# A change to a kernel

A Trainium2 kernel in Tile for eight cores. Each change is traced through the code before it is run; then its result is given, and at the end why.

## The inputs

From the reference program:

~~~python
D_MODEL = 1024
BATCH = 1
SEQ = 256
DEPTH = 4
CTX_LEN = 256
GRID_W = 64
N_MIXERS = 3
N_HEADS = 16
HEAD_DIM = D_MODEL // N_HEADS
ATTN_SCALE = HEAD_DIM ** -0.5
WIN_ROWS_MAX = 8
WIN_COLS = 16
RPB_ROWS = 2 * WIN_ROWS_MAX - 1
RPB_COLS = 2 * WIN_COLS - 1
CONF_KERNEL = 31
SHORT_KERNEL = 3
D_FF = 4 * D_MODEL
N_MOD = 6
EPS = 1e-6
N_NA = (DEPTH + 2) // 3
N_CONF = (DEPTH + 1) // 3
N_SC = DEPTH // 3
kernel_name = "hybrid_na_conformer_shortconv_dit"
_first_inputs = setup_float32
_narrow_inputs = setup_float32
~~~

The reference program's inputs, by name, type and shape, before any split over the cores:

~~~text
x: bfloat16 [1, 256, 1024]
c: bfloat16 [1, 1024]
ctx: bfloat16 [1, 256, 1024]
c_ctx: bfloat16 [1024]
mod_w: bfloat16 [4, 1024, 6144]
mod_b: bfloat16 [4, 6144]
norm1_g: bfloat16 [4, 1024]
norm2_g: bfloat16 [4, 1024]
mlp_w1: bfloat16 [4, 1024, 4096]
mlp_w2: bfloat16 [4, 4096, 1024]
na_wqkv: bfloat16 [2, 1024, 3072]
na_wo: bfloat16 [2, 1024, 1024]
na_rpb: bfloat16 [2, 16, 15, 31]
cv_w1: bfloat16 [1, 1024, 2048]
cv_b1: bfloat16 [1, 2048]
cv_dw: bfloat16 [1, 31, 1024]
cv_dwb: bfloat16 [1, 1024]
cv_ln_g: bfloat16 [1, 1024]
cv_ln_b: bfloat16 [1, 1024]
cv_w2: bfloat16 [1, 1024, 1024]
cv_b2: bfloat16 [1, 1024]
sc_win: bfloat16 [1, 1024, 3072]
sc_conv: bfloat16 [1, 3, 1024]
sc_wout: bfloat16 [1, 1024, 1024]
final_g: bfloat16 [1024]
~~~

## The kernel

This version passes the check below. Parts that the changes do not touch are left out, as marked.

~~~python
import dataclasses
import ml_dtypes
import numpy as np
import concourse.bass as bass
from concourse import mybir
BF = mybir.dt.bfloat16
F32 = mybir.dt.float32
ALU = mybir.AluOpType
ACT = mybir.ActivationFunctionType
AX = mybir.AxisListType
T = 128
KIND = 256
EPS = 1e-6
FILL = 0.8
NEG = -1e30
LAT, CTX = 0, 1
CORES = ("core_a", "core_b", "hbm")
def input_shard_spec():
    ax = CORES
    return {
        "norm2_g": (None, ax),
        "mlp_w1": (None, None, ax),
# ... lines 23 to 52 left out
    def __init__(self, us, hot=True):
        self.us, self.hot = us, hot
class On:
    def __init__(self, *aps, hot=True):
        self.aps, self.hot = aps, hot
class Clock:
    HOP = 0.12
    def __init__(self):
        self.free = dict.fromkeys(("tensor", "vector", "scalar", "gpsimd", "dma"), 0.0)
        self.ready = {}
    @staticmethod
    def key(ap):
        return ap.tensor.name
    def when(self, aps):
        return max([self.ready.get(self.key(a), 0.0) for a in aps], default=0.0)
    def cost(self, eng, method, out, ins):
        n = int(np.prod(out.shape[1:]))
        if eng == "tensor":
            slow = 4 if ins[0].dtype == F32 else 1
            return max(0.03, n * slow * 0.000513)
        n = max([n] + [int(np.prod(a.shape[1:])) for a in ins])
        if eng == "scalar":
            return 0.12 + n / 1400
        if eng == "gpsimd":
            return 0.1 + n / 450
        fast = method in ("tensor_scalar", "tensor_copy")
        return 0.07 + n / (1400 if fast else 960)
    def run(self, eng, method, out, ins, extra):
        t = max(self.free[eng], self.when(ins) + self.HOP if ins else 0.0)
        t += self.cost(eng, method, out, ins)
        self.free[eng] = t
        for o in (out, *extra):
            self.ready[self.key(o)] = t
    def transfer(self, dst, src):
        t = max(self.free["gpsimd"], self.when([src]) + self.HOP)
        self.free["gpsimd"] = t + 0.04
        n = int(np.prod(src.shape[1:])) * (2 if src.dtype == F32 else 1) * src.shape[0] / 128
        if n > 600:
            n /= 8
        self.free["dma"] = max(t + 0.4, self.free["dma"]) + n * 0.0057
        self.ready[self.key(dst)] = self.free["dma"] + 0.35
class Engine:
    def __init__(self, eng, name, clock):
        self.eng, self.name, self.clock = eng, name, clock
    def __getattr__(self, method):
        call = getattr(self.eng, method)
        if method in ("dma_start", "partition_id", "preload_act_table_set"):
            return call
        def issue(*args, **kw):
            aps = [a for a in args if isinstance(a, bass.AP)]
            extra = [kw["accum_out"]] if "accum_out" in kw else []
            ins = aps[1:] + [a for k, a in kw.items() if isinstance(a, bass.AP) and k != "accum_out"]
            self.clock.run(self.name, method, aps[0], ins, extra)
            return call(*args, **kw)
        return issue
class Engines:
    def __init__(self, nc, clock):
        self.nc = nc
        for name in ("tensor", "vector", "scalar", "gpsimd"):
            setattr(self, name, Engine(getattr(nc, name), name, clock))
    def __getattr__(self, name):
        return getattr(self.nc, name)
class Kern:
    def __init__(self, tc, ins, outs):
        self.clock = Clock()
        self.tc, self.nc, self.ins, self.out = tc, Engines(tc.nc, self.clock), ins, outs[0]
        self.uid = 0
    def mm(self, shape=(128, 512), dt=F32):
        return self.pmm.tile(list(shape), dt, tag="mm", name="mm")
    def sm(self, shape, dt=F32):
        return self.psm.tile(list(shape), dt, tag="sm", name="sm")
    def wk(self, shape, dt, tag, bufs=2):
        return self.work.tile(list(shape), dt, tag=tag, name=tag, bufs=bufs)
    def next_sem(self):
        s = self.cc.sems[self.uid]
        self.uid += 1
        return s
    def send(self, pairs):
        sem, total = self.next_sem(), 0
        pairs = [(d if isinstance(d, bass.AP) else d[:], src, pat) for d, src, pat in pairs]
        for dst, src, pat in pairs:
            self.clock.transfer(dst, src)
            kw = {"rearrange": pat[1]} if pat[0] == "a2a" else {"repeat": pat[1]}
            total += self.cc.remote_dma_broadcast_einops(dst, src, remote_sem=sem, **kw)
        return sem, total, [d for d, _, _ in pairs]
    def arrive(self, sent):
        sem, total, dsts = sent
        self.cc.wait_inc(sem, total, acquire=dsts, expected_ns=2500)
    def paced(self, inst, depth):
        q = self.loads
        if depth and len(q) >= depth:
            self.tc.add_manual_dep(
                inst.ins, q[-depth].ins.name,
                mybir.DependencyInfo(mybir.DependencyClass.Sync, mybir.DependencyReason.DATA),
                reason="load pacing")
        q.append(inst)
    def load_weights(self):
        nc, ins, W = self.nc, self.ins, self.wpool
        pid = self.pid_s
        own = bass.ds(pid * 128, 128)
        self.loads, depth = [], 0
        def ld(out, in_):
            self.paced(nc.sync.dma_start(out=out, in_=in_), depth)
        def mod(l):
            n, first = (4, 2048) if l == 0 else (6, 0)
            t = self.mpool.tile([128, 8, 768], BF, tag="modw", name="modw")
            for a in range(0, n, 2):
                cols = bass.ds(pid * (128 * n) + (first + a * 128), 256)
                for b in range(2):
                    ld(
                        out=t[:, 4 * b:4 * b + 4, a * 128:(a + 2) * 128],
                        in_=ins["mod_w"][l, b * 512:(b + 1) * 512, cols].rearrange("(k p) c -> p k c", p=128))
            self.modw[l] = t
        def strided(src, nb, name):
            t = W.tile([128, 8, nb, 128], BF, name=name, tag="win", bufs=3)
            for k in range(8):
                ld(
                    out=t[:, k], in_=src[k * 128:(k + 1) * 128, :].rearrange("p (j c) -> p j c", j=nb)[:, :, own])
            return t
        def plain(src, kt, n, name, parts=2):
            t = W.tile([128, kt, n], BF, name=name, tag=name[:2], bufs=4 if n == 128 else 3)
            s = src.rearrange("(k p) c -> p k c", p=128)
            st = kt // parts
            for a in range(parts):
                ld(out=t[:, a * st:(a + 1) * st], in_=s[:, a * st:(a + 1) * st])
            return t
        def mlp(l):
            self.w1[l] = plain(ins["mlp_w1"][l], 8, 512, f"w1_{l}", 4)
            self.w2[l] = plain(ins["mlp_w2"][l], 4, 1024, f"w2_{l}", 4)
        self.modw, self.w1, self.w2, self.wqkv, self.wo = {}, {}, {}, {}, {}
        t = W.tile([128, 8, 512], BF, name="modw_first", tag="w1", bufs=3)
        self.modw["first"] = t
# ... lines 185 to 187 left out
        self.xin = W.tile([128, 2, 2, 1024], BF, name="xin", tag="w1", bufs=3)
        for kind, src in ((CTX, ins["ctx"]), (LAT, ins["x"])):
            for a in range(2):
                ld(out=self.xin[:, kind, a], in_=src[0, a * 128:(a + 1) * 128, :])
        depth = 4
        self.wqkv[0] = strided(ins["na_wqkv"][0], 3, "wqkv0")
        self.clock.ready[t[:].tensor.name] = 4.2
        self.clock.ready[self.xin[:].tensor.name] = 6.5
        self.clock.ready[self.wqkv[0][:].tensor.name] = 10.5
        self.wide = {k: W.tile([128, 8, 3, 128], BF, name=f"wide{k}", tag="win", bufs=3) for k in (CTX, LAT)}
        self.xT = W.tile([128, 2, 8, KIND], BF, name="xT", tag="w2", bufs=3)
        self.wlow = W.tile([128, 8, 512], BF, name="wlow", tag="w2", bufs=3)
        for t in (*self.wide.values(), self.xT, self.wlow):
            nc.gpsimd.memset(t[:].rearrange("p a b c -> p (a b c)" if len(t.shape) == 4 else "p a b -> p (a b)")[:, 0:1], 0.0)
        self.load_rpb(0)
        mod(0)
# ... lines 204 to 218 left out
        mod(3)
        self.wqkv[1] = strided(ins["na_wqkv"][1], 3, "wqkv1")
        self.wo[1] = plain(ins["na_wo"][1], 8, 128, "wo1")
        mlp(3)
    def load_small(self):
        nc, ins, C = self.nc, self.ins, self.cpool
        cf = C.tile([128, 320], BF, name="constb")
        table = nc.inline_tensor(_consts(), "consts")
        cond = C.tile([16, 128], BF, name="cond")
        rows = C.tile([N_EARLY - 16, 128], BF, name="rows")
# ... lines 229 to 234 left out
        nc.scalar.dma_start(out=rows[R_N2 - 16:R_N2 - 12, :], in_=ins["norm2_g"][:, :])
        pid = nc.gpsimd.partition_id()
        b0 = ins["mod_b"][0]
        nc.sync.dma_start(out=rows[R_MODB0 - 16:R_MODB0 - 14, :],
                          in_=b0[bass.ds(self.pid_s * 256, 256)].rearrange("(m c) -> m c", c=128))
        nc.gpsimd.dma_start(out=rows[R_MODB0 - 14:R_MODB0 - 10, :],
                            in_=b0[bass.ds(pid * 512 + 2048, 512)].rearrange("(m c) -> m c", c=128))
        self.cf, self.cond, self.rows0 = cf, cond, rows
    def load_rpb(self, sl):
        nc, ins = self.nc, self.ins
        b = self.cpool.tile([128, 7, 64], BF, name=f"rpb{sl}")
        for h in range(2):
            base = ins["na_rpb"][sl, h]
            ap = dataclasses.replace(base, offset=base.offset + 4 * 31 + 15 - 63, ap=[[1, 64], [31, 7], [1, 64]])
            nc.sync.dma_start(out=b[h * 64:(h + 1) * 64], in_=ap)
        self.bias[sl] = b
    def load_late(self):
        nc, ins, C = self.nc, self.ins, self.cpool
        rows = C.tile([N_ROWS - N_EARLY, 128], BF, name="rows1")
        def put(r, n, src):
            nc.sync.dma_start(out=rows[r - N_EARLY:r - N_EARLY + n, :], in_=src)
        pid = self.pid_s
        put(R_FG, 1, ins["final_g"][:].rearrange("(r c) -> r c", r=1))
# ... lines 258 to 268 left out
    def prepare(self):
        nc, C = self.nc, self.cpool
        cf, rows, xin = self.cf, self.rows0, self.xin[:].rearrange("p s t (k c) -> p s t k c", k=8)
        self.identb = cf[:, 0:128]
        self.flip = cf[:, 128:256]
        self.maskf = cf[:, 256:320]
        self.onesb = C.tile([128, 1], BF, name="onesb")
        nc.vector.memset(self.onesb[:], 1.0)
        self.onesf = C.tile([128, 1], F32, name="onesf")
        nc.vector.memset(self.onesf[:], 1.0)
        self.eps = C.tile([128, 1], F32, name="eps")
        nc.vector.memset(self.eps[:], EPS)
        self.avg8 = C.tile([8, 128], F32, name="avg8")
        nc.vector.memset(self.avg8[:], 1.0 / 1024.0)
        self.avg8b = C.tile([8, 128], BF, name="avg8b")
        nc.vector.memset(self.avg8b[:], 1.0 / 1024.0)
        self.pc = C.tile([128, N_ROWS], F32, name="pc")
        ps = self.sm([128, 16], BF)
        nc.tensor.transpose(ps[:], self.cond[:], self.identb[0:16, 0:16])
        craw = self.pc[:, R_C:R_C + 16]
        nc.vector.tensor_copy(craw, ps[:])
        th = C.tile([128, 16], F32, name="cth")
        nc.vector.tensor_scalar(th[:], craw, -80.0, None, ALU.max)
        nc.scalar.activation(th[:], th[:], ACT.Exp, scale=-1.0)
        nc.vector.tensor_scalar(th[:], th[:], 1.0, None, ALU.add)
        nc.vector.reciprocal(th[:], th[:])
        nc.vector.tensor_tensor(th[:], craw, th[:], ALU.mult)
        self.cs = C.tile([128, 2, 16], BF, name="cs")
        nc.vector.tensor_copy(self.cs[:, 0], th[:])
        nc.vector.tensor_tensor(self.cs[:, 1], th[:], self.cs[:, 0], ALU.subtract)
        w = self.modw["first"]
        cs = self.cs[:].rearrange("p e (s k) -> p (e s) k", s=2)
        ps = self.sm([128, 2, 4])
        snd = C.tile([128, 2, 2], F32, name="modfirst")
        for m in range(2):
            for k in range(8):
                nc.tensor.matmul(ps[:, m, :], w[:, k, m * 128:(m + 1) * 128], cs[:, :, k], start=k == 0, stop=k == 7)
        pr = self.sm([128, N_EARLY - 16], BF)
        nc.tensor.transpose(pr[:], rows[:], self.identb[0:N_EARLY - 16, 0:N_EARLY - 16])
        nc.vector.tensor_copy(self.pc[:, 16:N_EARLY], pr[:])
        for m in range(2):
            nc.vector.tensor_scalar(snd[:, m], ps[:, m, 0:2], self.pc[:, R_MODB0 + m:R_MODB0 + m + 1], None, ALU.add)
        for m in range(2):
            nc.vector.tensor_tensor(snd[:, m], ps[:, m, 2:4], snd[:, m], ALU.add)
        sent = self.send([(self.modfirst, snd[:].rearrange("p m s -> p (m s)"), ("ag", "R p f -> S p R f"))])
        self.x = {}
        self.ss = C.tile([128, 4], F32, name="ss")
        self.rb = C.tile([128, 2, 4], BF, name="rb")
        self.R0 = {}
        for g in (2, 3, 0, 1):
            sq = self.wk([128, 8, T], BF, f"big{g}", 1)
            nc.scalar.activation(sq[:], xin[:, g // 2, g % 2], ACT.Square, accum_out=self.ss[:, g:g + 1])
        for g in (2, 3, 0, 1):
            px = self.mm([128, 8, 128], BF)
            for k in range(8):
                nc.tensor.transpose(px[:, k], xin[:, g // 2, g % 2, k], self.identb)
            dst = self.xT[:, g // 2, :, g % 2 * T:(g % 2 + 1) * T]
            if g < 2:
                nc.scalar.copy(dst, px[:])
            else:
                nc.vector.tensor_copy(dst, px[:])
        self.arrive(sent)
        v = self.modfirst[:].rearrange("p r (m s) -> p (r m) s", s=2)
        self.gsall = C.tile([128, 8, 2], F32, name="gsall")
        self.shall = C.tile([128, 8, 2], BF, name="shall")
        nc.vector.scalar_tensor_tensor(self.gsall[:], v[:, 8:16], 1.0,
                                       self.pc[:, R_N1F:R_N1F + 8, None].to_broadcast([128, 8, 2]), ALU.add, ALU.mult)
        nc.vector.tensor_copy(self.shall[:], v[:, 0:8])
    def first_rms(self, kind):
        nc = self.nc
        ss, rb = self.ss, self.rb
        c = slice(2 * kind, 2 * kind + 2)
        lg = self.cpool.tile([128, 2], F32, name=f"ssl{kind}")
        nc.scalar.activation(lg[:], ss[:, c], ACT.Ln, scale=1.0 / 1024.0, bias=self.eps[:])
        nc.scalar.activation(ss[:, c], lg[:], ACT.Exp, scale=-0.5)
        nc.vector.tensor_copy(rb[:, 0, c], ss[:, c])
        nc.vector.tensor_tensor(rb[:, 1, c], ss[:, c], rb[:, 0, c], ALU.subtract)
        pr = self.sm([128, 2, T])
        for t in range(2):
            for e in range(2):
                nc.tensor.matmul(pr[:, t], rb[:, e, 2 * kind + t:2 * kind + t + 1].to_broadcast([128, 128]),
                                 self.identb, start=e == 0, stop=e == 1)
        R = self.R0[kind] = self.cpool.tile([128, 2, T], F32, name=f"R0{kind}")
        nc.scalar.copy(R[:, :, 0:T], pr[:])
    def first_qkv(self, kind):
        nc = self.nc
        w, wide, low = self.wqkv[0], self.wide[kind], self.wlow
        loq = kind == LAT
        xt = self.xT[:, kind]
        j0, lows = (0, {0: 0, 1: 1}) if loq else (1, {1: 2})
        def scale(k):
            g = self.gsall[:, k, kind:kind + 1]
            if loq:
                nc.scalar.activation(wide[:, k], w[:, k], ACT.Copy, scale=g)
            else:
                nc.vector.tensor_scalar(wide[:, k], w[:, k], g, None, ALU.mult)
        def cut(k):
            g = self.gsall[:, k, kind:kind + 1]
            a = min(lows.values())
            dst = low[:, k, a * 128:(a + len(lows)) * 128].rearrange("p (j c) -> p j c", c=128)
            src = slice(j0, j0 + len(lows))
            nc.vector.scalar_tensor_tensor(dst, w[:, k, src], g, wide[:, k, src], ALU.mult, ALU.subtract)
        if not loq:
            scale(0)
            for k in range(8):
                if k < 7:
                    scale(k + 1)
                cut(k)
        else:
            for k in range(8):
                scale(k)
            for k in range(8):
                cut(k)
        order = (2, 1, 0) if loq else (1, 2, 0)
        ps = {j: self.mm() for j in order} if not loq else {}
        def part(j, k, low_):
            lhs = low[:, k, lows[j] * 128:lows[j] * 128 + 128] if low_ else wide[:, k, j]
            nc.tensor.matmul(ps[j][:, 0:KIND], lhs, xt[:, k], start=k == 0 and not low_,
                             stop=k == 7 and low_ == (j in lows))
        if not loq:
            for k in range(8):
                for j in order:
                    part(j, k, False)
                    if j in lows:
                        part(j, k, True)
            pb = self.sm([128, 3, 2])
            for j in range(3):
                for k in range(8):
                    nc.tensor.matmul(pb[:, j], w[:, k, j], self.shall[:, k], start=k == 0, stop=k == 7)
            self.bias0 = self.cpool.tile([128, 3, 2], F32, name="bias0")
            nc.scalar.copy(self.bias0[:], pb[:])
        self.first_rms(kind)
        for j in order:
            if loq:
                ps[j] = self.mm()
                for e in range(1 + (j in lows)):
                    for k in range(8):
                        part(j, k, e == 1)
            yield 0.0
            t = self.wk([128, 2, T + 2], F32, "f2", 5)
            nc.vector.tensor_tensor(t[:, :, 0:T], ps[j][:, 0:KIND].rearrange("p (a t) -> p a t", a=2),
                                    self.R0[kind][:, :, 0:T], ALU.mult)
            b = self.bias0[:, j, kind:kind + 1]
            tv = t[:, :, 0:T]
            if j == 1:
                nc.scalar.activation(self.kTf[:, kind].rearrange("p (a t) -> p a t", a=2), tv, ACT.Identity, bias=b)
                if kind == CTX:
                    nc.vector.tensor_scalar(self.kT[:, kind].rearrange("p (a t) -> p a t", a=2), tv, b, None, ALU.add)
            elif j == 2:
                vt = self.wk([128, 2, T], BF, f"vw{kind}", 1)
                nc.scalar.activation(vt[:], tv, ACT.Identity, bias=b)
            else:
                q = self.qbdf if loq else self.qbd
                for h in range(2):
                    p = slice(h * 64, h * 64 + 64)
                    src = tv[p].rearrange("p a (r c) -> p a r c", r=2)
                    dst = q[p, :, h, :].rearrange("p (a r) c -> p a r c", a=2)
                    if h:
                        nc.vector.tensor_scalar(dst, src, b[p], None, ALU.add)
                    else:
                        nc.scalar.activation(dst, src, ACT.Identity, bias=b[p])
        yield On(vt[:])
        for a in range(2):
            pv = self.sm([128, 128], BF)
            nc.tensor.transpose(pv[:], vt[:, a], self.identb)
            nc.vector.tensor_copy(self.V[:, kind, a], pv[:])
        for a in range(2):
            g = 2 * kind + a
            self.x[g] = self.wk([128, T], F32, f"x{g}", 3)
            nc.vector.tensor_copy(self.x[g][:], self.xT[:, kind, bass.ds(self.pid_v, 1), a * T:(a + 1) * T].rearrange("p k t -> p (k t)"))
            self.done.add((g, "kv", 0))
        yield 0.0
    def mask(self, sl):
        b = self.bias[sl][:]
        self.nc.gpsimd.tensor_tensor(b, b, self.maskf[:, None, :].to_broadcast([128, 7, 64]), ALU.add)
    def late_params(self):
        nc = self.nc
        n = N_ROWS - N_EARLY
        ps = self.sm([128, n], BF)
        nc.tensor.transpose(ps[:], self.rows1[:], self.identb[0:n, 0:n])
        nc.vector.tensor_copy(self.pc[:, N_EARLY:N_ROWS], ps[:])
    def late_consts(self):
        nc, C = self.nc, self.cpool
        self.diag = C.tile([128, 31, 128], BF, name="diag")
        self.diag3 = C.tile([128, 3, 128], BF, name="diag3")
        yield 0.2
        for j in range(34):
            d, r = (self.diag[:, j], R_DW + j) if j < 31 else (self.diag3[:, j - 31], R_SC + j - 31)
            if j % 2:
                nc.scalar.activation(d, self.identb, ACT.Copy, scale=self.pc[:, r:r + 1])
                yield Wait(0.3, hot=False)
            else:
                nc.vector.tensor_scalar(d, self.identb, self.pc[:, r:r + 1], None, ALU.mult)
    def mod(self, l):
        nc, C = self.nc, self.cpool
        n, col = (4, R_MODB0 + 2) if l == 0 else (6, R_MODB + 6 * l - 6)
        w = self.modw[l]
# ... lines 466 to 472 left out
        snd = C.tile([128, n, 2], F32, name=f"modsnd{l}")
        for s in (LAT, CTX):
            nc.vector.tensor_tensor(snd[:, :, s], ps[:, :, s], self.pc[:, col:col + n], ALU.add)
            nc.vector.tensor_tensor(snd[:, :, s], ps[:, :, 2 + s], snd[:, :, s], ALU.add)
# ... lines 477 to 479 left out
        own = C.tile([128, 6, 2], F32, name=f"modown{l}")
        v = self.modall[l][:].rearrange("p r (m s) -> p (r m) s", s=2).rearrange("p (j b) s -> p b j s", b=8)
        nc.vector.tensor_copy(own[:, 6 - n:6], v[:, bass.ds(self.pid_v, 1)].rearrange("p b j s -> p (b j) s"))
        gs = C.tile([128, 2, 2], F32, name=f"gs{l}")
        for e, (row, j) in enumerate(((R_N1, 1), (R_N2, 4))):
            if l or e:
                nc.vector.tensor_scalar(gs[:, e, :], own[:, j, :], 1.0, self.pc[:, row + l:row + l + 1], ALU.add, ALU.mult)
        self.gs[l], self.own[l] = gs, own
    def rsqrt(self, out, in_):
        nc = self.nc
        n = in_.shape[-1]
        lg = self.wk([128, T + 2], F32, "f", 8)
        nc.scalar.activation(lg[:, 0:n], in_, ACT.Ln, bias=self.eps[:])
        nc.scalar.activation(out, lg[:, 0:n], ACT.Exp, scale=-0.5)
    def square(self, s):
        sq = self.wk([128, T], BF, f"sq{s}")
        self.nc.scalar.activation(sq[:], self.x[s][:], ACT.Square)
        return sq
    def send_scaled(self, s, scale, shift):
        nc = self.nc
        pl = self.wk([128, T + 2], BF, f"pl{s}")
        nc.vector.tensor_scalar(pl[:, 0:T], self.x[s][:], scale, None, ALU.mult)
        nc.vector.tensor_copy(pl[:, T:T + 2], shift.to_broadcast([128, 2]))
        b = self.turn[s] = 1 - self.turn[s]
        return self.send([(self.ev[s][b], pl[:, 0:T + 2], ("ag", "R p f -> S p R f"))])
    def send_row(self, s, sq, parts):
        nc = self.nc
        ps = self.sm([1, T])
        nc.tensor.matmul(ps[:], self.onesb[:], sq[:], start=True, stop=True)
        row = self.wk([1, 2, T], BF, f"rowb{s}", 1)
        nc.scalar.copy(row[:, 0], ps[:])
        if parts == 2:
            nc.vector.tensor_tensor(row[:, 1], ps[:], row[:, 0], ALU.subtract)
        return self.send([(
            self.rows[s][:].rearrange("p a t -> p (a t)")[:, 0:parts * T],
            row[:, 0:parts].rearrange("p a t -> p (a t)"), ("ag", "R p f -> S (R p) f"))])
    def send_norm(self, s, l, n):
        m = s // 2
        while l not in self.own:
            yield Wait(0.3)
        sent = self.send_scaled(s, self.gs[l][:, n, m:m + 1], self.own[l][:, 3 * n, m:m + 1])
        sq = self.square(s)
        yield On(sq[:])
        parts = 2 if l == 3 and n == 0 else 1
        row = self.send_row(s, sq, parts)
        ev = self.ev[s][self.turn[s]]
        yield On(ev[:], hot=False)
        self.arrive(sent)
        self.got[s] = ev, (parts, row)
    def scale_row(self, s, sent_row):
        nc = self.nc
        parts, sent_row = sent_row
        self.arrive(sent_row)
        pr = self.sm([128, T])
        for e in range(parts):
            nc.tensor.matmul(pr[:], self.avg8b[:], self.rows[s][:].rearrange("p a t -> p (a t)")[:, e * T:(e + 1) * T], start=e == 0, stop=e == parts - 1)
        self.rsqrt(self.R[s][:, 0:T], pr[:])
    def mms(self, lhs, rhs, n, ps=None, stop=True, cols=T):
        start = ps is None
        if start:
            ps = self.mm()
        for k in range(n):
            self.nc.tensor.matmul(ps[:, 0:cols], lhs(k), rhs(k), start=start and k == 0, stop=stop and k == n - 1)
        return ps
    def proj(self, ev, lhs, stop=True):
        return self.mms(lhs, lambda k: ev[:, k, 0:T + 1], 8, None, stop, T + 1)
    def scaled(self, ps, s):
        t = self.wk([128, T + 2], F32, "f", 8)
        self.nc.vector.tensor_tensor(t[:, 0:T + 1], ps[:, 0:T + 1], self.R[s][:, 0:T + 1], ALU.mult)
        return t
    def proj2(self, ev, lhs):
        ps = self.mm((128, 2, 256))
        for e in range(2):
            for k in range(8):
                self.nc.tensor.matmul(ps[:, e, 0:T + 1], lhs(e, k), ev[:, k, 0:T + 1], start=k == 0, stop=k == 7)
        return ps
    def scaled2(self, ps, s):
        t = self.wk([128, 2, T + 2], F32, "f2", 5)
        self.nc.vector.tensor_tensor(
            t[:, :, 0:T + 1], ps[:, :, 0:T + 1], self.R[s][:, None, 0:T + 1].to_broadcast([128, 2, T + 1]), ALU.mult)
        return t
    def out_proj(self, s, pay, lhs, gate):
        b = self.turn[s] = 1 - self.turn[s]
        ev = self.ev[s][b]
        sent = self.send([(ev, pay[:, 0:T + 2], ("ag", "R p f -> S p R f"))])
        yield On(ev[:])
        self.arrive(sent)
        ps = self.mms(lhs, lambda k: ev[:, k, 0:T], 8, None, True, T)
        self.add_res(s, ps[:, 0:T], gate)
        yield 0.55
    def add_res(self, s, ps, gate):
        x = self.wk([128, T], F32, f"x{s}", 3)
        self.nc.vector.scalar_tensor_tensor(x[:], ps, gate, self.x[s][:], ALU.mult, ALU.add)
        self.x[s] = x
    def mlp(self, s, l):
        nc = self.nc
        yield from self.send_norm(s, l, 1)
        ev, sent_row = self.got[s]
        w1, w2 = self.w1[l], self.w2[l]
        h = [self.wk([128, 2, T], BF, f"h{e}{s}", 1) for e in range(2)]
        def up(c):
            return self.proj2(ev, lambda e, k: w1[:, k, (c + e) * 128:(c + e + 1) * 128])
        def relu2(c, ps):
            t = self.scaled2(ps, s)
            for e in range(2):
                nc.vector.tensor_scalar(t[:, e, 0:T], t[:, e, 0:T], t[:, e, T:T + 1], 0.0, ALU.add, ALU.max)
            nc.scalar.activation(h[c // 2][:], t[:, :, 0:T], ACT.Square)
        first = up(0)
        yield 1.1
        self.scale_row(s, sent_row)
        second = up(2)
        relu2(0, first)
        yield 1.2
        relu2(2, second)
        yield On(h[0][:], hot=False)
        part = self.wk([128, 8, T], BF, f"big{s}", 1)
        def down(ps, d, ks):
            for k in ks:
                nc.tensor.matmul(ps, w2[:, k, d * 128:(d + 1) * 128], h[k // 2][:, k % 2], start=k == 0, stop=k == 3)
        pa, pb = self.mm([128, 4, T]), self.mm([128, 4, T])
        down(pa[:, 0], 0, (0, 1))
        down(pb[:, 0], 4, (0, 1))
        yield On(h[1][:], hot=False)
        down(pa[:, 0], 0, (2, 3))
        down(pb[:, 0], 4, (2, 3))
        for d in range(1, 4):
            down(pa[:, d], d, range(4))
        nc.scalar.copy(part[:, 0:4], pa[:])
        yield 1.0
        for d in range(1, 4):
            down(pb[:, d], 4 + d, range(4))
        nc.vector.tensor_copy(part[:, 4:6], pb[:, 0:2])
        nc.scalar.copy(part[:, 6:8], pb[:, 2:4])
        yield 0.8
        rv = self.rv[s]
        sent = self.send([(rv, part[:], ("a2a", "R p S f -> S p R f"))])
        yield On(rv[:])
        self.arrive(sent)
        ps = self.mms(lambda k: self.identb, lambda k: rv[:, k], 8)
        self.add_res(s, ps[:, 0:T], self.own[l][:, 5, s // 2:s // 2 + 1])
        yield 0.55
    def qkv(self, s, l, sl, want_q):
        nc = self.nc
        yield from self.send_norm(s, l, 0)
        ev, sent_row = self.got[s]
        w = self.wqkv[sl]
        kind, half = divmod(s, 2)
        mine = slice(half * T, half * T + T)
        def block(j):
            return self.proj(ev, lambda k: w[:, k, j, :])
# ... lines 630 to 637 left out
        v = self.wk([128, T], BF, f"vT{s}", 1)
        nc.scalar.activation(v[:], t[:, 0:T], ACT.Identity, bias=t[:, T:T + 1])
        if want_q:
            pq = block(0)
# ... lines 642 to 654 left out
    def attend(self, s, sl):
        nc = self.nc
        kind, half = divmod(s, 2)
# ... lines 658 to 667 left out
        PT = self.wk([128, 4, 2, T], BF, f"big{s}", 1)
# ... lines 669 to 671 left out
        def scores(qr):
            S = self.mm()
# ... lines 674 to 685 left out
            P = self.wk([128, 512], BF, "P", 5)
            nc.scalar.activation(P[:, 0:n], S[:, 0:n], ACT.Exp, bias=mx[:, 0:1], scale=0.125, accum_out=mx[:, 1:2])
            st[qr] = P, mx
        def norm(qr):
            P, mx = st[qr]
            nc.vector.reciprocal(mx[:, 1:2], mx[:, 1:2])
            nc.vector.tensor_scalar(P[:, 0:n], P[:, 0:n], mx[:, 1:2], None, ALU.mult)
        def flip(qr):
            P, _ = st[qr]
            pt = self.mm([128, 4, 2, 64], BF)
            for c in range(nk):
                nc.tensor.transpose(pt[:, c].rearrange("p h q -> p (h q)"), P[:, c * 128:(c + 1) * 128], self.identb)
            at = (qr - qrs[0]) * 64
            dst = PT[:, 0:nk, :, at:at + 64]
            if qr % 2:
                nc.scalar.copy(dst, pt[:, 0:nk])
            else:
                nc.vector.tensor_copy(dst, pt[:, 0:nk])
        yield On(qb[:], kb[:], self.V[:], hot=False)
        scores(qrs[0])
# ... lines 706 to 712 left out
        pay = self.wk([128, T + 2], BF, f"pl{s}")
        nc.gpsimd.memset(pay[:, nt:nt + 2], 0.0)
        for h in range(2):
            p = slice(h * 64, h * 64 + 64)
            o = self.mm()
            for c in range(nk):
                ss, cc = (LAT, c) if kind == LAT and c < 2 else (CTX, c % 2)
                nc.tensor.matmul(o[p, 0:nt], self.V[:, ss, cc, h * 64:(h + 1) * 64], PT[:, c, h, 0:nt],
                                 start=c == 0, stop=c == nk - 1)
            if h:
# ... lines 723 to 727 left out
    def sigmoid(self, z):
        nc = self.nc
        t = self.wk([128, T], F32, "f", 8)
        nc.vector.scalar_tensor_tensor(t[:], z[:], -1.0, z[:], ALU.mult, ALU.min)
        nc.scalar.activation(t[:], t[:], ACT.Exp)
        nc.scalar.activation(t[:], t[:], ACT.Ln, bias=1.0)
        yield On(t[:])
        nc.vector.scalar_tensor_tensor(t[:], z[:], 0.0, t[:], ALU.min, ALU.subtract)
        nc.scalar.activation(t[:], t[:], ACT.Exp)
        return t
    def conformer(self, s, l):
        nc = self.nc
        yield from self.send_norm(s, l, 0)
        ev, sent_row = self.got[s]
        while not self.taps:
            yield Wait(0.3)
        w = self.cvw1
        own = self.own[l]
        both = self.proj2(ev, lambda e, k: w[:, k, 1 - e, :])
        yield 1.1
# ... lines 748 to 758 left out
        kind, half = divmod(s, 2)
        u = self.upad[kind]
        nc.vector.scalar_tensor_tensor(u[:, 15 + half * T:15 + half * T + T], ta[:, 0:T], bb[:, 0:1], th[:], ALU.add, ALU.mult)
        gb = self.wk([128, 1], F32, f"gb{s}", 1)
        nc.vector.tensor_scalar(gb[:, 0:1], own[:, 2, s // 2:s // 2 + 1], self.pc[:, R_B2:R_B2 + 1], None, ALU.mult)
        x2 = self.wk([128, T], F32, f"x{s}", 3)
        nc.vector.tensor_scalar(x2[:], self.x[s][:], gb[:, 0:1], None, ALU.add)
        self.x[s] = x2
        self.done.add((s, "u"))
        yield On(u[:], hot=False)
        while (s ^ 1, "u") not in self.done:
            yield Wait(0.2, hot=False)
        ps = self.mm()
        for j in range(31):
# ... lines 773 to 777 left out
        nc.vector.tensor_scalar(us[:, 0], ps[:, 0:T], dwb, None, ALU.add)
        nc.scalar.activation(us[:, 1], ps[:, 0:T], ACT.Square, bias=dwb)
        yield On(us[:])
        pst = self.sm([1, 2, T])
# ... lines 782 to 794 left out
        m2 = self.wk([128, T], F32, "f", 8)
        nc.scalar.activation(m2[:], pm[:, 0], ACT.Square)
        nc.vector.tensor_tensor(d[:], us[:, 0], pm[:, 0], ALU.subtract)
        var = self.wk([128, T], F32, "f", 8)
        nc.vector.tensor_tensor(var[:], pm[:, 1], m2[:], ALU.subtract)
        nc.vector.tensor_scalar(var[:], var[:], 0.0, None, ALU.max)
        self.rsqrt(var[:], var[:])
        yield On(var[:])
        nc.vector.tensor_tensor(d[:], d[:], var[:], ALU.mult)
        y = self.wk([128, T], F32, "f", 8)
        nc.vector.tensor_scalar(y[:], d[:], self.pc[:, R_LNG:R_LNG + 1], self.pc[:, R_LNB:R_LNB + 1], ALU.mult, ALU.add)
        th2 = yield from self.sigmoid(y)
        yield On(th2[:])
        pay = self.wk([128, T + 2], BF, f"pl{s}")
        nc.gpsimd.memset(pay[:, T:T + 2], 0.0)
        nc.vector.tensor_tensor(pay[:, 0:T], y[:], th2[:], ALU.mult)
        self.pay[s] = pay
    def shortconv(self, s, l):
# ... lines 813 to 823 left out
        v = self.wk([128, T], F32, "f", 8)
        nc.scalar.activation(v[:], tv[:, 0:T], ACT.Identity, bias=tv[:, T:T + 1])
        kind, half = divmod(s, 2)
        u = self.cpad[kind]
        nc.vector.scalar_tensor_tensor(
            u[:, 1 + half * T:1 + half * T + T], tcg[:, 0:T], tcg[:, T:T + 1], v[:], ALU.add, ALU.mult)
        tb = self.scaled(pb, s)
        self.done.add((s, "c"))
        yield On(u[:], hot=False)
        while (s ^ 1, "c") not in self.done:
            yield Wait(0.2, hot=False)
        ps = self.mm()
        for j in range(3):
            nc.tensor.matmul(ps[:, 0:T], self.diag3[:, j], u[:, half * T + j:half * T + j + T], start=j == 0, stop=j == 2)
        pay = self.wk([128, T + 2], BF, f"pl{s}")
        nc.gpsimd.memset(pay[:, T:T + 2], 0.0)
        nc.vector.scalar_tensor_tensor(pay[:, 0:T], tb[:, 0:T], tb[:, T:T + 1], ps[:, 0:T], ALU.add, ALU.mult)
        self.pay[s] = pay
        yield 0.0
    def final(self, s):
        nc = self.nc
        x = self.x[s]
        xf = self.wk([128, 128], BF, f"pl{s}")
        nc.vector.tensor_scalar(xf[:], x[:], self.pc[:, R_FG:R_FG + 1], None, ALU.mult)
        sq = self.wk([128, 128], BF, f"sq{s}")
        nc.scalar.activation(sq[:], x[:], ACT.Square)
        yield On(sq[:], xf[:])
        px = self.mm([128, 128], BF)
        nc.tensor.transpose(px[:], xf[:], self.identb)
        pss = self.sm([128, 1])
        nc.tensor.matmul(pss[:], sq[:], self.onesb[:], start=True, stop=True)
        pf = self.wk([128, 128], BF, "pf", 2)
        fs = self.wk([128, 1], F32, "fs", 2)
# ... lines 857 to 861 left out
        self.arrive(sent)
        ss = self.wk([128, 1], F32, "fss", 2)
        nc.vector.tensor_reduce(ss[:], fsa[:].rearrange("p r t -> p t r"), AX.X, ALU.add)
        lg = self.wk([128, 1], F32, "fsl", 2)
        nc.scalar.activation(lg[:], ss[:], ACT.Ln, scale=1.0 / 1024.0, bias=self.eps[:])
        nc.scalar.activation(ss[:], lg[:], ACT.Exp, scale=-0.5)
        o = self.wk([128, 8, 128], BF, f"big{s}", 1)
        nc.vector.tensor_scalar(o[:, 0:6], ev[:, 0:6], ss[:], None, ALU.mult)
        nc.scalar.activation(o[:, 6:8], ev[:, 6:8], ACT.Copy, scale=ss[:])
        nc.sync.dma_start(out=self.out[0, s * 128:(s + 1) * 128, :], in_=o[:].rearrange("p r c -> p (r c)"))
        yield 0.1
    def run(self):
        tc, nc = self.tc, self.nc
        from contextlib import ExitStack
        with ExitStack() as st:
            self.cpool = C = st.enter_context(tc.sbuf_pool(name="consts", bufs=1))
            self.wpool = st.enter_context(tc.sbuf_pool(name="weights", bufs=1))
            self.mpool = st.enter_context(tc.sbuf_pool(name="modw", bufs=2))
# ... lines 880 to 884 left out
            self.junk = self.pjunk.tile([128, 320], F32, name="junk")
            self.done, self.masked = set(), set()
            self.taps, self.bias = False, {}
            self.turn, self.gs, self.own, self.got, self.pay = [0] * 4, {}, {}, {}, {}
            self.ev = [[C.tile([128, 8, T + 2], BF, name=f"ev{g}{i}") for i in range(2)] for g in range(4)]
            self.rv = [C.tile([128, 8, T], BF, name=f"rv{g}") for g in range(4)]
            self.rows = [C.tile([8, 2, T], BF, name=f"ra{g}") for g in range(4)]
            self.srow = [C.tile([8, 2 * T], F32, name=f"sra{g}") for g in range(4)]
            self.modall = [C.tile([128, 8, 12 if l else 8], F32, name=f"modall{l}") for l in range(4)]
            self.modfirst = C.tile([128, 8, 4], F32, name="modfirsts")
            self.fsa = [C.tile([128, 8, 1], F32, name=f"fsa{h}") for h in range(2)]
            outs = [*sum(self.ev, []), *self.rv, *self.rows, *self.srow, *self.modall, self.modfirst, *self.fsa]
            self.R = [C.tile([128, T + 2], F32, name=f"R{g}") for g in range(4)]
            self.qbd = C.tile([128, 4, 2, 64], BF, name="qbd")
            self.qbdf = C.tile([128, 4, 2, 64], F32, name="qbdf")
            self.kTf = C.tile([128, 2, KIND], F32, name="kTf")
            self.kT = C.tile([128, 2, KIND], BF, name="kT")
            self.V = C.tile([128, 2, 2, 128], BF, name="V")
            self.upad = [C.tile([128, KIND + 30], BF, name=f"upad{s}") for s in range(2)]
            self.cpad = [C.tile([128, KIND + 2], BF, name=f"cpad{s}") for s in range(2)]
            self.pid_v = nc.vector.partition_id()
            self.cc = st.enter_context(tc.collective(
                replica_groups=[list(range(8))], shared_outs=[t[:] for t in outs], sems=96))
            st.enter_context(tc.manual_schedule(engines={
                mybir.EngineType.PE, mybir.EngineType.Activation, mybir.EngineType.DVE, mybir.EngineType.Pool}))
            self.load_small()
            self.load_weights()
            for g in range(4):
                nc.gpsimd.memset(self.R[g][:, T:T + 2], 1.0)
            for s in range(2):
                nc.gpsimd.memset((self.qbd, self.qbdf)[s][:], 0.0)
                nc.gpsimd.memset(self.upad[s][:], 0.0)
                nc.gpsimd.memset(self.cpad[s][:], 0.0)
            self.prepare()
            self.drive()
    def stream(self, s):
        kind = s // 2
        for l in range(4):
            last = l == 3
            self.at[s] = l, 0
            if l % 3 == 0:
                sl = l // 3
                if last:
                    yield from self.qkv(s, l, sl, kind == LAT)
                if last and kind == CTX:
                    return
                yield from self.attend(s, sl)
                w = self.wo[sl]
            else:
                yield from (self.conformer if l == 1 else self.shortconv)(s, l)
                w = self.cvw2 if l == 1 else self.scwo
            self.at[s] = l, 1
            yield from self.out_proj(s, self.pay[s], lambda k: w[:, k, :], self.own[l][:, 2, kind:kind + 1])
            self.at[s] = l, 2
            yield from self.mlp(s, l)
        yield from self.final(s)
    def upkeep(self):
        while (2, "kv", 0) not in self.done:
            yield Wait(0.5)
        yield from self.mod(0)
        for l in range(3):
            while max(self.at.values()) < (l, 2):
                yield Wait(0.5)
            if l == 0:
                self.late_params()
            yield from self.mod(l + 1)
            if l == 0:
                yield from self.late_consts()
                self.taps = True
    def rank(self, g):
        if g not in self.at:
            return {"first1": (-1, 0), "first0": (0, 4)}.get(g, (99, 0))
        return 3 * self.at[g][0] + self.at[g][1], (g + 2) % 4
    def idle(self, us):
        self.debt += us * FILL
        while self.debt >= 0.17:
            self.debt -= 0.17
            self.nc.nc.tensor.matmul(self.junk[:], self.identb, self.cf[:], start=True, stop=True)
    def drive(self):
        self.at = dict.fromkeys(range(4), (0, 0))
        gens = {"first1": self.first_qkv(CTX), "first0": self.first_qkv(LAT)}
        gens.update((g, self.stream(g)) for g in (2, 3, 0, 1))
        gens["upkeep"] = self.upkeep()
        wants = dict.fromkeys(gens, Wait(0.0))
        since = dict.fromkeys(gens, 0.0)
        clock = self.clock
        def ready(g):
            w = wants[g]
            return since[g] + w.us if isinstance(w, Wait) else clock.when(w.aps) + 0.05
        while gens:
            now = clock.free["tensor"]
            can = [g for g in gens if ready(g) <= now]
            if not can:
                then = min(ready(g) for g in gens)
                self.idle(then - now)
                clock.free["tensor"] = then
                continue
            g = min(can, key=lambda g: (not wants[g].hot, self.rank(g), ready(g)))
            try:
                got = next(gens[g])
            except StopIteration:
# ... lines 986 to 988 left out
                continue
            wants[g] = got if isinstance(got, (Wait, On)) else Wait(0.0, hot=False)
            since[g] = clock.free["tensor"]
def kernel(tc, ins, outs):
    Kern(tc, ins, outs).run()
~~~

## The check

Each version is built for the chip and then run in the instruction-level simulator with its race detector on. The run must end, and the outputs must be finite and agree with the reference within bounds. A version can fail by a data race, a semaphore race, a deadlock, NaN or inf, wrong values, a read of memory that it has not written, or a refusal by the build. The simulator fills memory that was never written with NaN and refuses most reads of bytes that still belong to an earlier tile. Tile gives a tile its slot at its first write; tiles of one tag take their slots in the order in which the code first writes them, while other ready work may be reordered; a deadlock over slots is found when the kernel is built. The race detector takes semaphore waits and drains, with what follows from them, as order. Queue order serves between TensorE's matmuls and transposes, except in the row-tile case below; on another engine it does not order a compute instruction's write after an earlier compute instruction's read, whatever the distance. It also counts as data races, when nothing orders them, two engines on one PSUM bank and 32-partition quadrant, reads included; two matmuls from different row tiles of one tiling mode into one bank and quadrant; and two Pool instructions in which different Q7 cores both read or both write the same 16 partitions, the cores being counted from each operand's start partition. A wait on an engine's compute instruction covers its earlier compute instructions. Most reads of SBUF or PSUM bytes last written under another tensor's name are refused, padding included.

## Change 1, to the kernel above

~~~diff
--- before.py
+++ after.py
@@ -315,9 +315,14 @@
         self.ss = C.tile([128, 4], F32, name="ss")
         self.rb = C.tile([128, 2, 4], BF, name="rb")
         self.R0 = {}
-        for g in (2, 3, 0, 1):
-            sq = self.wk([128, 8, T], BF, f"big{g}", 1)
-            nc.scalar.activation(sq[:], xin[:, g // 2, g % 2], ACT.Square, accum_out=self.ss[:, g:g + 1])
+        lg = C.tile([128, 4], F32, name="ssl")
+        for kind in (CTX, LAT):
+            c = slice(2 * kind, 2 * kind + 2)
+            for t in range(2):
+                sq = self.wk([128, 8, T], BF, f"big{2 * kind + t}", 1)
+                nc.scalar.activation(sq[:], xin[:, kind, t], ACT.Square, accum_out=self.ss[:, 2 * kind + t:2 * kind + t + 1])
+            nc.scalar.activation(lg[:, c], self.ss[:, c], ACT.Ln, scale=1.0 / 1024.0, bias=self.eps[:])
+            nc.scalar.activation(self.ss[:, c], lg[:, c], ACT.Exp, scale=-0.5)
         for g in (2, 3, 0, 1):
             px = self.mm([128, 8, 128], BF)
             for k in range(8):
@@ -333,20 +338,30 @@
         self.shall = C.tile([128, 8, 2], BF, name="shall")
         nc.vector.scalar_tensor_tensor(self.gsall[:], v[:, 8:16], 1.0,
                                        self.pc[:, R_N1F:R_N1F + 8, None].to_broadcast([128, 8, 2]), ALU.add, ALU.mult)
-        nc.vector.tensor_copy(self.shall[:], v[:, 0:8])
+        w, low = self.wqkv[0], self.wlow
+        gain = [[self.gsall[:, k, kind:kind + 1] for k in range(8)] for kind in (LAT, CTX)]
+        for k in range(8):
+            for kind in (CTX, LAT):
+                nc.vector.tensor_scalar(self.wide[kind][:, k], w[:, k], gain[kind][k], None, ALU.mult)
+            if k == 0:
+                nc.vector.tensor_copy(self.shall[:], v[:, 0:8])
+            nc.gpsimd.scalar_tensor_tensor(
+                low[:, k, 256:384], w[:, k, 1], gain[CTX][k], self.wide[CTX][:, k, 1], ALU.mult, ALU.subtract)
+            if k == 0:
+                self.first_rms(CTX)
+        for k in range(8):
+            eng = nc.gpsimd if k % 3 == 2 else nc.vector
+            eng.scalar_tensor_tensor(low[:, k, 0:256].rearrange("p (j c) -> p j c", j=2), w[:, k, 0:2], gain[LAT][k],
+                                     self.wide[LAT][:, k, 0:2], ALU.mult, ALU.subtract)
     def first_rms(self, kind):
         nc = self.nc
-        ss, rb = self.ss, self.rb
         c = slice(2 * kind, 2 * kind + 2)
-        lg = self.cpool.tile([128, 2], F32, name=f"ssl{kind}")
-        nc.scalar.activation(lg[:], ss[:, c], ACT.Ln, scale=1.0 / 1024.0, bias=self.eps[:])
-        nc.scalar.activation(ss[:, c], lg[:], ACT.Exp, scale=-0.5)
-        nc.vector.tensor_copy(rb[:, 0, c], ss[:, c])
-        nc.vector.tensor_tensor(rb[:, 1, c], ss[:, c], rb[:, 0, c], ALU.subtract)
+        nc.vector.tensor_copy(self.rb[:, 0, c], self.ss[:, c])
+        nc.vector.tensor_tensor(self.rb[:, 1, c], self.ss[:, c], self.rb[:, 0, c], ALU.subtract)
         pr = self.sm([128, 2, T])
         for t in range(2):
             for e in range(2):
-                nc.tensor.matmul(pr[:, t], rb[:, e, 2 * kind + t:2 * kind + t + 1].to_broadcast([128, 128]),
+                nc.tensor.matmul(pr[:, t], self.rb[:, e, 2 * kind + t:2 * kind + t + 1].to_broadcast([128, 128]),
                                  self.identb, start=e == 0, stop=e == 1)
         R = self.R0[kind] = self.cpool.tile([128, 2, T], F32, name=f"R0{kind}")
         nc.scalar.copy(R[:, :, 0:T], pr[:])
@@ -355,30 +370,7 @@
         w, wide, low = self.wqkv[0], self.wide[kind], self.wlow
         loq = kind == LAT
         xt = self.xT[:, kind]
-        j0, lows = (0, {0: 0, 1: 1}) if loq else (1, {1: 2})
-        def scale(k):
-            g = self.gsall[:, k, kind:kind + 1]
-            if loq:
-                nc.scalar.activation(wide[:, k], w[:, k], ACT.Copy, scale=g)
-            else:
-                nc.vector.tensor_scalar(wide[:, k], w[:, k], g, None, ALU.mult)
-        def cut(k):
-            g = self.gsall[:, k, kind:kind + 1]
-            a = min(lows.values())
-            dst = low[:, k, a * 128:(a + len(lows)) * 128].rearrange("p (j c) -> p j c", c=128)
-            src = slice(j0, j0 + len(lows))
-            nc.vector.scalar_tensor_tensor(dst, w[:, k, src], g, wide[:, k, src], ALU.mult, ALU.subtract)
-        if not loq:
-            scale(0)
-            for k in range(8):
-                if k < 7:
-                    scale(k + 1)
-                cut(k)
-        else:
-            for k in range(8):
-                scale(k)
-            for k in range(8):
-                cut(k)
+        lows = {0: 0, 1: 1} if loq else {1: 2}
         order = (2, 1, 0) if loq else (1, 2, 0)
         ps = {j: self.mm() for j in order} if not loq else {}
         def part(j, k, low_):
@@ -397,7 +389,8 @@
                     nc.tensor.matmul(pb[:, j], w[:, k, j], self.shall[:, k], start=k == 0, stop=k == 7)
             self.bias0 = self.cpool.tile([128, 3, 2], F32, name="bias0")
             nc.scalar.copy(self.bias0[:], pb[:])
-        self.first_rms(kind)
+        else:
+            self.first_rms(kind)
         for j in order:
             if loq:
                 ps[j] = self.mm()
~~~

### Trace

1. Hunks in order.
- Hunk 1 (`prepare`, squares): one `lg` tile `ssl` [128,4] F32 in the consts pool. Per kind (CTX, then LAT) come two Squares with `accum_out`, then Ln and Exp on that kind's two columns of `self.ss`. Tags `big2`, `big3`, `big0`, `big1`.
- Hunk 2 (end of `prepare`): all scaling of `wide[CTX]`, `wide[LAT]` goes to VectorE. The residuals in `low` are split between GpSimd and VectorE. `shall` is written after the first scales, and `first_rms(CTX)` is called at k = 0.
- Hunk 2 also strips Ln and Exp from `first_rms`; the `rb`, `pr` (tag `sm`) and `R0` work stays.
- Hunk 3 (`first_qkv`): `scale`, `cut`, `j0` and the loops go; `lows` stays.
- Hunk 4: `first_rms(kind)` is called there for LAT only.

2. Hunk 1 columns. With `CTX` = 1, `c` = 2:4, and t = 0, 1 accumulate into columns 2 and 3 from `xin[:, 1, 0]` and `xin[:, 1, 1]`. With `LAT` = 0, `c` = 0:2, and the columns are 0 and 1. The old loop for g = 2, 3, 0, 1 used g // 2 and g % 2, the same pairs. The `big` tiles are first written as big2, big3, big0, big1, as before. Each is [128,8,128] against an input of `xin[:, kind, t]`, which the rearrange makes [128,8,128].

3. Is `ss` read before the accumulator lands? Ln reads `ss[:, 2:4]` right after the Square that writes column 3. The Trainium skill, VectorE page, warns that a ScalarE accumulator output used by the next operation can be stale without a semaphore. Here the accumulator is passed as `accum_out=self.ss[...]`, a tile access, and Tile records it and emits the wait for a read after a write. The code sets a manual order of engines but still has no hand-written waits for these accesses, so that tracking is what orders them. The Exp writing `ss[:, c]` reads `lg[:, c]`, and its writes follow Ln's read by the same tracking. The LAT Squares touch other columns. `self.eps` is memset earlier in `prepare`. No unwritten byte of `lg` is read. This closes.

4. Values of the statistic. Ln with scale 1/1024 and bias eps, then Exp with scale -0.5, gives the same rsqrt as the removed lines. `first_rms` then copies `ss[:, c]` to `rb[:, 0, c]` and writes the remainder to `rb[:, 1, c]`. After hunk 1 `ss` already holds the rsqrt, and Ln is not applied twice because both activations left `first_rms`. Closed.

5. Hunk 2, scaling. `gain` is built over `(LAT, CTX)`, so gain[0] is LAT and gain[1] is CTX, matching `self.gsall[:, k, kind:kind + 1]`. Trip k = 0: `wide[CTX][:, 0]` = `w[:, 0]` × gain[1][0], then LAT with gain[0][0]; shapes [128,3,128] on both sides, and a [128,1] F32 pointer scalar. Trips k = 4 and k = 7 are the same with other indices. `gsall` is written on VectorE just before, and Tile orders that read. `self.wqkv[0]`, `self.wide` and `self.wlow` are created in `load_weights`, and `run` calls that before `prepare`. The `wide` and `wlow` memsets on column 0 overlap k = 0 writes from another engine; these are tile accesses and are ordered as a write after a write.

6. Residuals for CTX. `low[:, k, 256:384]` is [128,128], with `w[:, k, 1]` and `wide[CTX][:, k, 1]` both [128,128]. The old `cut` had a = 2 and j0 = 1, so the same columns and source. `part` reads `lows[1] * 128` = 256 for CTX. All eight k are written in the first loop.

7. Residuals for LAT. k = 2 and k = 5 go to GpSimd, and 0, 1, 3, 4, 6, 7 to VectorE. The destination `low[:, k, 0:256]` viewed as [128,2,128] matches `w[:, k, 0:2]` and `wide[LAT][:, k, 0:2]`. `part` reads columns 0 and 128 for j = 0 and 1, and j = 2 has no low part. Each byte read was written under the name `wlow`. CTX and LAT columns are disjoint, and within the LAT columns the two engines take different k, so their residuals do not overwrite each other.

8. Is the GpSimd instruction legal? Its operands `low`, `w`, `wide`, `gsall` are all SBUF; none is PSUM, which GpSimd cannot touch. It needs an fp32 pointer scalar, two bf16 tensors and bf16 output. The Trainium skill does not say whether GpSimd has `scalar_tensor_tensor`; it lists elementwise work there as slower rather than excluded, with the ordinary path in fp32. The passing code shows a GpSimd `tensor_tensor` in `mask`, which proves less. This is the one point left open, as a possible refusal by the build. With fp32 arithmetic, w × g − wide rounds the same residual.

9. Pool against Pool, and against VectorE. All operands start at partition 0 and cover 128 partitions, so each Q7 core keeps its own 16 partitions in every instruction; no two cores write one group. The inputs written by VectorE (`wide`, `gsall`) reach GpSimd through Tile's semaphores. VectorE's two-SBUF-input instructions start both inputs in quadrant 0, so the hang condition on differing quadrants is absent.

10. Does the early `first_rms(CTX)` form a cycle? VectorE order: `gsall`, two scales, `shall`, `rb` pair, then k = 1 on. TensorE order: px transposes, four `pr` matmuls, then CTX projections. ScalarE: `R0` copy after the px copies. `pr` needs `rb`, `rb` needs the ScalarE Exp issued before the px copies, and the `R0` copy needs `pr`. Every edge points to an earlier line. GpSimd waits only on VectorE scaling, and no scale waits on GpSimd `low` writes.

11. PSUM slots. `pr` takes an `sm` slot after earlier `sm` tiles, whose readers (`craw`, `snd`, `pc`) are issued earlier. `pb` comes later, after `pr`'s reader `R0` copy is issued. The `sm` depth is in left-out lines of `run`, but a depth of one already works here. Each accumulation in `pr` runs start to stop before the next, with e = 0 then 1 for t = 0, then t = 1; two live PSUM tiles never share a bank.

12. Hunks 3 and 4. After removal, `j0` has no reader; `lows` serves `part`. `shall` is written before `pb` matmuls read it. `R0[CTX]` comes from `prepare`, and `R0[LAT]` from the `else` branch before the LAT products. For CTX, the loop over `order` reads `self.R0[1]`, already set. `bias0` is set in the CTX branch, whose generator ranks first at (-1, 0).

13. Clock effect. More modelled work on VectorE and GpSimd changes `clock.ready`, and so how `drive` interleaves the streams. That alters the emission order of `f`, `f2` and `mm` tiles. `drive` and several generators are partly left out, so a slot cycle cannot be excluded, but no printed line shows one. The `xT`, `wlow` and `win` slots are released after reads that are still emitted in the first phase. The consts pool loses one small tile, as `ssl` replaces two.

14. Weighing. No printed access lacks a writer or an order, and all shapes and columns agree. The riskiest new access is `nc.gpsimd.scalar_tensor_tensor` into `low`. Its data is closed by `wide` being written on the lines just above it and tracked by tile; its support on the engine stays the chief doubt, ahead of a changed interleaving. The forecast is a pass, with a build refusal as the main alternative.

Verdict before the run: it passes the check (chance of passing: 77 in 100).

### Result

The version was refused by the build.

~~~text
ValueError: I-448: Engine Pool is invalid for TensorScalarPtr instruction. Must be DVE. A scalar_tensor_tensor runs only on the Vector engine (DVE), and the compiler refuses the program. Use nc.vector.scalar_tensor_tensor
~~~

## Trying a fix

Step 8 left this refusal open. `TensorScalarPtr` on `Pool` in I-448 is `nc.gpsimd.scalar_tensor_tensor` in the CTX residual of hunk 2; the `eng` line repeats the slip at k = 2 and 5. VectorE must issue all sixteen residuals, with their operands unchanged.

~~~diff
--- before.py
+++ after.py
@@ -346,12 +346,11 @@
             if k == 0:
                 nc.vector.tensor_copy(self.shall[:], v[:, 0:8])
-            nc.gpsimd.scalar_tensor_tensor(
+            nc.vector.scalar_tensor_tensor(
                 low[:, k, 256:384], w[:, k, 1], gain[CTX][k], self.wide[CTX][:, k, 1], ALU.mult, ALU.subtract)
             if k == 0:
                 self.first_rms(CTX)
         for k in range(8):
-            eng = nc.gpsimd if k % 3 == 2 else nc.vector
-            eng.scalar_tensor_tensor(low[:, k, 0:256].rearrange("p (j c) -> p j c", j=2), w[:, k, 0:2], gain[LAT][k],
-                                     self.wide[LAT][:, k, 0:2], ALU.mult, ALU.subtract)
+            nc.vector.scalar_tensor_tensor(low[:, k, 0:256].rearrange("p (j c) -> p j c", j=2), w[:, k, 0:2], gain[LAT][k],
+                                           self.wide[LAT][:, k, 0:2], ALU.mult, ALU.subtract)
     def first_rms(self, kind):
         nc = self.nc
~~~

Both residual loops now use the engine that the message names, as the removed `cut` did with the same kinds of operands. Each residual follows the scale it reads, and no tile or byte is added. The ten moved instructions change the modelled VectorE and GpSimd times, so `drive` may interleave the streams differently and meet a slot cycle that the refusal hid. No printed line shows one, so a pass is likely. Chance of passing: 87 in 100.

The patched version passed the check.

The run confirms that the build takes the residuals on VectorE and that the check finds no other fault in the patched version, which was not run on a chip. No run tested the change to either residual loop alone. The patch cures the fault and adds no order for its own sake. It gives up GpSimd's ten residual instructions, so the split and its possible overlap go, while the scaling stays in `prepare`.

## Why change 1 failed

What decides is an engine rule of the build, which the message itself states: a `scalar_tensor_tensor` belongs to the Vector engine. Operand memory, shapes and partitions play no part in it.

Before change 1 the same arithmetic stood in `cut`, as `nc.vector.scalar_tensor_tensor(dst, w[:, k, src], g, wide[:, k, src], ALU.mult, ALU.subtract)`. The choice of `nc.vector` protected it.

On a chip. The build refuses this version, so no program exists and nothing reaches a chip.

The trace in hindsight. Step 8 asked the right question, then left it as "the one point left open", and step 14 forecast a pass over it. Step 8 argued that elementwise work on GpSimd is "slower rather than excluded". That concerns the engine in general and settles nothing about this instruction.

The printed code gave a warning: every `scalar_tensor_tensor` in the printed kernel before the change is on `nc.vector`, while printed Pool compute is `memset` and the `tensor_tensor` in `mask`. Such usage proves no rule, but it gave the new engine no support.

Step 11 overreached: "a depth of one already works here" is false. The depth of `psm` is not printed, but in `prepare` the `sm` tile `ps` with the modulation sums is read only after the next `sm` tile, `pr`, has been written and copied to `self.pc`, and those reads need that copy, so a depth of one would deadlock. Step 10's "GpSimd waits only on VectorE scaling" leaves out the load of `w`. Neither decided the result.

To carry over. When a change moves an instruction to another engine, check that exact instruction on that engine: `scalar_tensor_tensor` must stay on the Vector engine, and a `tensor_tensor` that builds on Pool is no evidence for it.
